# A change to a kernel

A Trainium2 kernel in Tile. Each change is traced through the code before it is run; then its result is given, and at the end why.

## The inputs

From the reference program:

~~~python
D_MODEL = 1024
BATCH = 1
SEQ = 256
DEPTH = 2
N_MIXERS = 2
N_CONV_LAYERS = (DEPTH + 1) // 2
N_ATTN_LAYERS = DEPTH // 2
N_HEADS = 16
HEAD_DIM = D_MODEL // N_HEADS
MOBA_BLOCK = 256
MOBA_TOP_K = 3
Q_CHUNK = 64
CONV_WIDTH = 31
D_FF = 4 * D_MODEL
N_MOD = 6
EPS = 1e-6
kernel_name = "hybrid_conv_moba_adaln_trunk"
_drawn_inputs = setup_inputs
def setup_inputs(seed: int = 0) -> dict:
    key = jax.random.key(seed)
    ks = iter(jax.random.split(key, 32))
    nrm = lambda shape, s: jax.random.normal(next(ks), shape, jnp.float32) * s
    D = D_MODEL
    return {
        "x": nrm((BATCH, SEQ, D), 1.0),
        "c": nrm((BATCH, D), 1.0),
        "ada_w": nrm((DEPTH, D, N_MOD * D), 0.5 * D ** -0.5),
        "ada_b": nrm((DEPTH, N_MOD * D), 0.02),
        "mix_norm_g": 1.0 + nrm((DEPTH, D), 0.1),
        "mlp_norm_g": 1.0 + nrm((DEPTH, D), 0.1),
        "conv_w_in": nrm((N_CONV_LAYERS, D, 2 * D), D ** -0.5),
        "conv_b_in": nrm((N_CONV_LAYERS, 2 * D), 0.02),
        "conv_dw": nrm((N_CONV_LAYERS, CONV_WIDTH, D), CONV_WIDTH ** -0.5),
        "conv_dw_b": nrm((N_CONV_LAYERS, D), 0.02),
        "conv_ln_g": 1.0 + nrm((N_CONV_LAYERS, D), 0.1),
        "conv_ln_b": nrm((N_CONV_LAYERS, D), 0.02),
        "conv_w_out": nrm((N_CONV_LAYERS, D, D), D ** -0.5),
        "conv_b_out": nrm((N_CONV_LAYERS, D), 0.02),
        "attn_w_qkv": nrm((N_ATTN_LAYERS, D, 3 * D), D ** -0.5),
        "attn_q_norm_g": 1.0 + nrm((N_ATTN_LAYERS, HEAD_DIM), 0.1),
        "attn_k_norm_g": 1.0 + nrm((N_ATTN_LAYERS, HEAD_DIM), 0.1),
        "attn_w_o": nrm((N_ATTN_LAYERS, D, D), D ** -0.5),
        "mlp_w1": nrm((DEPTH, D, D_FF), D ** -0.5),
        "mlp_w2": nrm((DEPTH, D_FF, D), D_FF ** -0.5),
    }
def setup_inputs(seed=0):
    import zlib
    import numpy as np
    out = dict(_drawn_inputs(seed))
    spreads = {}
    factors = {'conv_b_in': 8.0,
     'conv_dw_b': 7.632,
     'conv_ln_b': 8.0,
     'conv_b_out': 8.0,
     'attn_q_norm_g': 8.0,
     'attn_k_norm_g': 6.435}
    for name, (base, spread) in spreads.items():
        noise = np.random.default_rng([zlib.crc32(name.encode()), seed]).standard_normal(out[name].shape)
        drawn = base * np.exp(spread * noise) if base else spread * noise
        out[name] = __import__('jax').numpy.asarray(drawn.astype(out[name].dtype))
    for name, factor in factors.items():
        out[name] = (out[name] * factor).astype(out[name].dtype)
    return out
~~~

## The kernel

This version passes the check below. Parts that the changes do not touch are left out, as marked.

~~~python
from contextlib import ExitStack
import concourse.bass as bass
import concourse.tile as tile
from concourse import mybir
from concourse.masks import make_identity
from concourse._compat import with_exitstack
F32 = mybir.dt.float32
F32R = mybir.dt.float32r
I32 = mybir.dt.int32
AF = mybir.ActivationFunctionType
OP = mybir.AluOpType
AX = mybir.AxisListType
P = 128
S = 256
D = 1024
KT = D // P
FF = 4096
H = 16
DH = 64
TAPS = 31
EPS = 1e-6
NE = S + 2
POOL_KT = 3
PE_CONV = (2, 3, 4, 5, 6, 7)
@with_exitstack
def trunk(ctx, tc, x, c, ada_w, ada_b, mix_g, mlp_g, w_in, b_in, dw, dw_b, ln_g, ln_b, w_out, b_out,
          w_qkv, qn_g, kn_g, w_o, w1, w2, out):
    nc = tc.nc
    sy, act, dve, pool, pe = nc.sync, nc.scalar, nc.vector, nc.gpsimd, nc.tensor
    const = ctx.enter_context(tc.tile_pool(name="const", bufs=1))
    wp = ctx.enter_context(tc.tile_pool(name="wp", bufs=3))
    work = ctx.enter_context(tc.tile_pool(name="work", bufs=3))
    small = ctx.enter_context(tc.tile_pool(name="small", bufs=4))
    mmp = ctx.enter_context(tc.tile_pool(name="mmp", bufs=4, space=bass.MemoryType.PSUM))
    axp = ctx.enter_context(tc.tile_pool(name="axp", bufs=3, space=bass.MemoryType.PSUM))
    dram = ctx.enter_context(tc.tile_pool(name="dram", bufs=2, space=bass.MemoryType.DRAM))
    def aux(name):
        return axp.tile([P, 512], F32, name=name, tag="ax")
    def aux1(name):
        return axp.tile([P, 512], F32, name=name, tag="a1", bufs=1)
    def mm_bank(name):
        return mmp.tile([P, 512], F32, name=name, tag="mm")
    cctx = ExitStack()
    cp = cctx.enter_context(tc.tile_pool(name="conv", bufs=1))
    sctx = ExitStack()
    sp = sctx.enter_context(tc.tile_pool(name="start", bufs=1))
    ident = const.tile([P, P], F32, name="ident")
    make_identity(nc, ident)
    VEC, cols = {}, {}
    def v128(ap):
        return ap.rearrange("l (n p) -> (l n) p", p=P)
    def stage(name, parts, eng):
        rows = sp.tile([P, P], F32, name=name + "r")
        at = 0
        for nm, ap, n in parts:
            if ap.shape[-1] == P:
                eng.dma_start(rows[at:at + n, :], ap)
            else:
                for h in range(2):
                    eng.dma_start(rows[at:at + 1, h * DH:(h + 1) * DH], ap)
            VEC[nm] = (name, at)
            at += n
        return rows[:at]
    def stage_t(name, rows):
        n = rows.shape[0]
        ps = aux1("vt")
        pe.transpose(ps[:, :n], rows, ident[:n, :n])
        cols[name] = const.tile([P, n], F32, name=name)
        dve.tensor_copy(cols[name], ps[:, :n])
    def V(name, i=0, n=1):
        t, at = VEC[name]
        return cols[t][:, at + i:at + i + n]
    rows_a = stage("va", [("c", v128(c), 8)], sy)
    warm = small.tile([P, 1], F32, name="warm")
    dve.memset(warm, 0.0)
    act.activation(warm, warm, AF.Sigmoid)
    rows_b = stage("vb", [("mix", v128(mix_g), 16), ("adab", v128(ada_b), 96)], act)
    cond = const.tile([P, KT, 32], F32, name="cond")
    dve.memset(cond, 0.0)
    stage_t("va", rows_a)
    csig = small.tile([P, KT], F32, name="csig")
# ... lines 82 to 92 stand in the diff
    sel = const.tile([P, 32], F32, name="sel")
    dve.tensor_add(sel, ident[:, 0:32], ident[:, 32:64])
    dve.tensor_add(sel, sel, ident[:, 64:96])
    dve.tensor_add(sel, sel, ident[:, 96:128])
    xT = const.tile([P, KT, S], F32, name="xT")
    xh = const.tile([P, KT, NE], F32R, name="xh")
    xl = const.tile([P, KT, NE], F32R, name="xl")
    pool.memset(xh[:, :, S:].bitcast(F32), 0.0)
    pool.memset(xl[:, :, S:].bitcast(F32), 0.0)
    rs_ext = const.tile([P, NE], F32, name="rs_ext")
    dve.memset(rs_ext, 1.0)
    mod = const.tile([P, 2, 6, KT], F32, name="mod")
    gm = const.tile([P, 2, 2, KT], F32, name="gm")
    def rsqrt(v, n):
        y = small.tile([P, 16], F32, name="rsq_y", tag="rsq_y")[:, :n]
        t = small.tile([P, 16], F32, name="rsq_t", tag="rsq_t")[:, :n]
        i = small.tile([P, 16], I32, name="rsq_i", tag="rsq_i")[:, :n]
        dve.tensor_scalar(i, v.bitcast(I32), 1, None, op0=OP.logical_shift_right)
        dve.tensor_scalar(y.bitcast(I32), i, -1.0, float(0x5F3759DF), op0=OP.mult, op1=OP.add)
        for _ in range(3):
            dve.tensor_mul(t, y, y)
            dve.scalar_tensor_tensor(t, t, -0.5, v, op0=OP.mult, op1=OP.mult)
            dve.scalar_tensor_tensor(y, t, 1.5, y, op0=OP.add, op1=OP.mult)
        return y
    def raw():
        return wp.tile([P, 2048], F32, name="raw", bufs=5)
    def load(src):
        r = raw()
        sy.dma_start(r, src)
        return r
    def split(r, pool_kt=POOL_KT):
        wh = wp.tile([P, 2048], F32R, name="wh")
        wl = wp.tile([P, 2048], F32R, name="wl")
        act.copy(wh, r)
        m = 256 * (8 - pool_kt)
        dve.tensor_sub(wl[:, :m], r[:, :m], wh[:, :m].bitcast(F32))
        if pool_kt:
            pool.tensor_tensor(wl[:, m:], r[:, m:], wh[:, m:].bitcast(F32), op=OP.subtract)
        return wh, wl
    def wview(w, a):
        return w.rearrange("p (a b) -> p a b", a=a)
    def kmajor(src):
        return src.rearrange("(k p) n -> p k n", p=P)
    def mm3(ps, wh, wl, ah, al, start, stop, **kw):
        pe.matmul(ps, wh, ah, start=start, stop=False, **kw)
        pe.matmul(ps, wh, al, start=False, stop=False, **kw)
        pe.matmul(ps, wl, ah, start=False, stop=stop, **kw)
    def ada_finish(l, v, i0, rs):
        n = rs.shape[1] // P
        ps = aux1("adac")
        for i in range(n):
            pe.matmul(ps[:, i:i + 1], rs[:, i * P:(i + 1) * P], ones1, start=True, stop=True)
        m = mod[:, l, v, i0:i0 + n]
        dve.tensor_add(m, ps[:, :n], V("adab", 48 * l + 8 * v + i0, n))
# ... lines 147 to 186 stand in the diff
        for i in range(0, KT, 2):
            ps = aux("xtp")
            for j in range(2):
                for t in range(2):
                    pe.transpose(ps[:, j * S + t * P:j * S + (t + 1) * P], xt[:, t, (i + j) * P:(i + j + 1) * P], ident)
            act.copy(xT[:, i:i + 2, :].rearrange("p a b -> p (a b)"), ps)
        ps = aux("r0b")
        for t in range(2):
            pe.transpose(ps[:, t * P:(t + 1) * P], r0[:, t:t + 1].to_broadcast([P, P]), ident)
# ... lines 196 to 209 stand in the diff
            pe.matmul(ps[:, 32 * i:32 * i + 32], Dr[:, i, :], ident[:32, :32], start=True, stop=True)
        dve.tensor_copy(dq.rearrange("p a b -> p (a b)"), ps[:, :256])
        ps = aux1("dwp")
        for i in range(KT):
# ... lines 214 to 239 stand in the diff
        for q in range(8):
            for g in range(4):
                pe.matmul(ps[32 * g:32 * g + 32, :S], W[:, g, q, :], G[:, g, 4 * q:4 * q + S],
                          start=(q == 0), stop=(q == 7), tile_position=(0, 32 * g))
        act.activation(vT[:, i, :], ps[:, :S], AF.Identity, bias=V("dw_b", i))
    def conv_dve(i):
        u, v = UT[i], vT[:, i, :]
        dve.tensor_scalar(v, u[:, 0:S], dwT[:, i, 0:1], V("dw_b", i), op0=OP.mult, op1=OP.add)
        for t in range(1, TAPS):
# ... lines 249 to 351 stand in the diff
    def norm_shift(l, v):
        sh = mod[:, l, v, :]
        act.copy(xh[:, :, S], sh)
        dve.tensor_sub(xl[:, :, S], sh, xh[:, :, S].bitcast(F32))
    def norm_scale(acc):
        ps = aux("nss")
        for t in range(2):
            pe.matmul(ps[:, t:t + 1], acc[:, t * P:(t + 1) * P], onesD[:, 0:1], start=True, stop=True)
        v = small.tile([P, 2], F32, name="nv")
        dve.tensor_scalar(v, ps[:, :2], EPS, None, op0=OP.add)
        r = rsqrt(v, 2)
        ps = aux("nrs")
        for t in range(2):
            pe.transpose(ps[:, t * P:(t + 1) * P], r[:, t:t + 1].to_broadcast([P, P]), ident)
        dve.tensor_copy(rs_ext[:, :S], ps[:, :S])
    def kouter(src, ah, al, gate, l, m, between=None):
        banks = [mm_bank("ko") for _ in range(4)]
# ... lines 369 to 380 stand in the diff
        norm_shift(l, 3)
        for n in range(KT):
            dve.scalar_tensor_tensor(xT[:, n, :], o8[n], gate[:, n:n + 1], xT[:, n, :], op0=OP.mult, op1=OP.add)
# ... lines 384 to 391 stand in the diff
        def fill():
            for f in slots.pop(0) if slots else ():
                f()
        with tc.tile_pool(name=f"mlp{l}", bufs=1) as mp:
            sh = mp.tile([P, FF // P, S], F32R, name="sh")
            sl = mp.tile([P, FF // P, S], F32R, name="sl")
            for b in range(FF // 256):
                wh, wl = split(load(kmajor(w1[l, :, b * 256:(b + 1) * 256])), 5 if l == 0 else 4)
                for j in range(2):
                    f = 2 * b + j
                    ps = mm_bank("m1")
                    for k in range(KT):
# ... lines 404 to 410 stand in the diff
                    act.activation(s, s, AF.Square)
                    dve.tensor_copy(sh[:, f, :], s)
                    dve.tensor_sub(sl[:, f, :], s, sh[:, f, :].bitcast(F32))
                fill()
            acc = work.tile([P, S], F32, name="acc", bufs=2)
            for b in range(D // 256):
                ps = mm_bank("m2")
                for kc in range(4):
                    wh, wl = split(load(kmajor(w2[l, kc * D:(kc + 1) * D, b * 256:(b + 1) * 256])), 5 if l == 0 else 4)
                    for j in range(2):
                        for k in range(KT):
                            o = 256 * k + P * j
                            kk = kc * KT + k
                            mm3(ps[:, j * S:(j + 1) * S], wh[:, o:o + P], wl[:, o:o + P], sh[:, kk, :], sl[:, kk, :],
                                start=(kk == 0 and j == 0), stop=(kk == FF // P - 1), skip_group_check=True)
                    fill()
                for j in range(2):
                    n = 2 * b + j
                    dve.scalar_tensor_tensor(xT[:, n, :], ps[:, j * S:(j + 1) * S], mod[:, l, 5, n:n + 1], xT[:, n, :],
                                             op0=OP.mult, op1=OP.add)
                    if l == 0:
                        norm_prep(1, 0, n, acc)
                if l == 1:
                    po = aux("ot")
                    for j in range(2):
# ... lines 436 to 442 stand in the diff
            if l == 0:
                norm_shift(1, 0)
                norm_scale(acc)
    seq = [(0, 5), (1, 1), (1, 0), (1, 2), (1, 4)]
    seq = [lambda l=l, v=v, q=q: ada_dve(l, v, q) for l, v in seq for q in range(4)]
    slots = [[] for _ in range(32)]
    for n, f in enumerate(seq):
        slots[n * 30 // len(seq)].append(f)
    mlp(0, slots)
    with tc.tile_pool(name="attn", bufs=1) as ap:
        dist = ap.tile([P, 384], F32, name="dist")
        pool.iota(dist[:, 0:128], pattern=[[1, 128]], base=0, channel_multiplier=-1, allow_small_or_imprecise_dtypes=True)
        pool.iota(dist[:, 128:384], pattern=[[1, 256]], base=-128, channel_multiplier=-1,
                  allow_small_or_imprecise_dtypes=True)
        for a, w, base in ((0, 128, 0), (128, 256, 128)):
            pool.affine_select(dist[:, a:a + w], dist[:, a:a + w], pattern=[[-1, w]], base=base, channel_multiplier=1,
                               compare_op=OP.is_ge, fill=-1e30)
        slopes = ap.tile([P, H], F32, name="slopes")
        for h in range(H):
            pool.memset(slopes[:, h:h + 1], 2.0 ** (-8.0 * (h + 1) / H))
        oh = ap.tile([P, KT, S], F32R, name="oh")
        ol = ap.tile([P, KT, S], F32R, name="ol")
        qt = (slice(0, 128), slice(128, 384))
        def heads4(b, tx):
            q = [ap.tile([P, S], F32, name="q", bufs=4) for _ in range(2)]
            k = [ap.tile([P, S], F32, name="k", bufs=4) for _ in range(2)]
            v = [ap.tile([P, S], F32, name="v", bufs=4) for _ in range(2)]
            st = aux("st")
            for z, dst in ((0, q), (1, k)):
                for j in range(2):
# ... lines 473 to 484 stand in the diff
            kb = aux("kb")
            for n in range(4):
                pe.transpose(kb[:, n * P:(n + 1) * P], rb[:, 2 * n:2 * n + 2, :].rearrange("p a b -> p (a b)"), ident)
            for j in range(2):
                dve.scalar_tensor_tensor(k[j], k[j], gqk, kb[:, j * S:(j + 1) * S], op0=OP.mult, op1=OP.mult)
            pvt = aux("pvt")
            for j in range(2):
                t = tx[2, j]
                dve.tensor_scalar(v[j], t[:, :S], t[:, S:S + 1], None, op0=OP.add)
                for tt in range(2):
                    pe.transpose(pvt[:, (2 * j + tt) * P:(2 * j + tt + 1) * P], v[j][:, tt * P:(tt + 1) * P], ident)
            vt = ap.tile([P, 4, P], F32, name="vt", bufs=2)
            act.copy(vt.rearrange("p a b -> p (a b)"), pvt)
            po = None
            for j in range(2):
                for h in range(2):
                    hs = slice(h * DH, (h + 1) * DH)
                    hd = 4 * b + 2 * j + h
                    bias = ap.tile([P, 384], F32, name="bias", bufs=3)
                    pool.tensor_tensor(bias, dist, slopes[:, hd:hd + 1].to_broadcast([P, 384]), op=OP.mult)
                    ss = aux("ss")
                    pe.matmul(ss[:, 0:128], q[j][hs, 0:128], k[j][hs, 0:128], start=True, stop=False,
                              skip_group_check=True)
                    pe.matmul(ss[:, 128:384], q[j][hs, 128:256], k[j][hs, 0:256], start=False, stop=True,
                              skip_group_check=True)
                    p = ap.tile([P, 384], F32, name="p", bufs=4)
                    mx = small.tile([P, 2], F32, name="mx")
                    sm = small.tile([P, 2], F32, name="sm")
                    for tt in range(2):
                        o = 4 * j + 2 * tt + h
                        dve.scalar_tensor_tensor(p[:, qt[tt]], ss[:, qt[tt]], r[:, o:o + 1], bias[:, qt[tt]],
                                                 op0=OP.mult, op1=OP.add)
                        dve.tensor_reduce(mx[:, tt:tt + 1], p[:, qt[tt]], axis=AX.X, op=OP.max, negate=True)
                        act.activation(p[:, qt[tt]], p[:, qt[tt]], AF.Exp, bias=mx[:, tt:tt + 1],
                                       accum_out=sm[:, tt:tt + 1])
                    dve.reciprocal(sm, sm)
                    for tt in range(2):
                        dve.tensor_scalar(p[:, qt[tt]], p[:, qt[tt]], sm[:, tt:tt + 1], None, op0=OP.mult)
                    pt = aux("pt")
                    for n in range(3):
                        pe.transpose(pt[:, n * P:(n + 1) * P], p[:, n * P:(n + 1) * P], ident)
                    pT = ap.tile([P, 384], F32, name="pT", bufs=3)
                    act.copy(pT, pt[:, :384])
                    if po is None:
                        po = aux1("po")
                    oc = po[hs, j * S:(j + 1) * S]
                    pe.matmul(oc, vt[:, 2 * j, hs], pT[:, 0:256], start=(j == 0), stop=False, skip_group_check=True)
                    pe.matmul(oc[:, 128:256], vt[:, 2 * j + 1, hs], pT[:, 256:384], start=False, stop=True,
                              skip_group_check=True)
                i = 2 * b + j
                act.copy(oh[:, i, :], po[:, j * S:(j + 1) * S])
                dve.tensor_sub(ol[:, i, :], po[:, j * S:(j + 1) * S], oh[:, i, :].bitcast(F32))
        for b in range(4):
            tx = {}
            for z in range(3):
                wh, wl = split(load(kmajor(w_qkv[0, :, z * D + b * 256:z * D + (b + 1) * 256])), 5)
                for j in range(2):
                    ps = mm_bank("qkv")
                    for k in range(KT):
                        o = 256 * k + P * j
                        mm3(ps[:, :NE], wh[:, o:o + P], wl[:, o:o + P], xh[:, k, :], xl[:, k, :],
                            start=(k == 0), stop=(k == KT - 1))
                    t = ap.tile([P, NE], F32, name="tqkv", bufs=8)
                    dve.tensor_mul(t, ps[:, :NE], rs_ext)
                    tx[z, j] = t
            heads4(b, tx)
            ada_dve(1, 3, b)
        kouter(w_o[0], oh, ol, mod[:, 1, 2, :], 1, 1)
    mlp(1, [[lambda q=q: ada_dve(1, 5, q)] for q in range(4)])
_INS = ["x", "c", "ada_w", "ada_b", "mix_norm_g", "mlp_norm_g", "conv_w_in", "conv_b_in", "conv_dw", "conv_dw_b",
        "conv_ln_g", "conv_ln_b", "conv_w_out", "conv_b_out", "attn_w_qkv", "attn_q_norm_g", "attn_k_norm_g",
        "attn_w_o", "mlp_w1", "mlp_w2"]
_OUTS = [((1, 256, 1024), "float32")]
def kernel(**inputs):
    import numpy as np
    import concourse.bacc as bacc
    from concourse.bass_utils import run_bass_kernel_spmd
    nc = bacc.Bacc("TRN2", target_bir_lowering=False, num_devices=1)
    arrays, args = {}, []
    for name in _INS:
        a = np.ascontiguousarray(inputs[name])
        arrays[f"in_{name}_dram"] = a
        args.append(nc.dram_tensor(f"in_{name}_dram", a.shape, mybir.dt.from_np(a.dtype), kind="ExternalInput").ap())
    for i, (shape, dtype) in enumerate(_OUTS):
        args.append(nc.dram_tensor(f"out_{i}_dram", shape, mybir.dt.from_np(np.dtype(dtype)), kind="ExternalOutput").ap())
# ... lines 570 to 573 left out
~~~

## The check

Each version is built for the chip and then run in the instruction-level simulator with its race detector on. The run must end, and the outputs must be finite and agree with the reference within bounds. A version can fail by a data race, a semaphore race, a deadlock, NaN or inf, wrong values, a read of memory that it has not written, or a refusal by the build. The simulator fills memory that was never written with NaN and refuses most reads of bytes that still belong to an earlier tile. Tile gives a tile its slot at its first write; tiles of one tag take their slots in the order in which the code first writes them, while other ready work may be reordered; a deadlock over slots is found when the kernel is built. The race detector takes semaphore waits and drains, with what follows from them, as order. Queue order serves between TensorE's matmuls and transposes, except in the row-tile case below; on another engine it does not order a compute instruction's write after an earlier compute instruction's read, whatever the distance. It also counts as data races, when nothing orders them, two engines on one PSUM bank and 32-partition quadrant, reads included; two matmuls from different row tiles of one tiling mode into one bank and quadrant; and two Pool instructions in which different Q7 cores both read or both write the same 16 partitions, the cores being counted from each operand's start partition. A wait on an engine's compute instruction covers its earlier compute instructions. Most reads of SBUF or PSUM bytes last written under another tensor's name are refused, padding included.

## Change 1, to the kernel above

~~~diff
--- before.py
+++ after.py
@@ -82,11 +82,15 @@
     act.activation(csig, V("c", 0, KT), AF.Sigmoid)
     dve.tensor_mul(cond[:, :, 0], V("c", 0, KT), csig)
     stage_t("vb", rows_b)
+    ones4 = const.tile([P, P], F32, name="ones4")
+    dve.memset(ones4, 1.0 / 512)
     ones1 = const.tile([P, 1], F32, name="ones1")
     dve.memset(ones1, 1.0)
     onesD = const.tile([P, P], F32, name="onesD")
     dve.memset(onesD, 1.0 / D)
-    hsel = const.tile([P, 2], F32, name="hsel")
+    sel4 = const.tile([P, 4], F32, name="sel4")
+    dve.tensor_copy(sel4, ident[:, 0:P:32])
+    hsel = const.tile([P, 32], F32, name="hsel")
     dve.memset(hsel, 0.0)
     for h in range(2):
         dve.memset(hsel[h * DH:(h + 1) * DH, h:h + 1], 1.0 / DH)
@@ -147,40 +151,80 @@
         if v in (1, 4):
             g = V("mix" if v == 1 else "mlp", 8 * l + i0, n)
             dve.scalar_tensor_tensor(gm[:, l, v // 4, i0:i0 + n], m, 1.0, g, op0=OP.add, op1=OP.mult)
-    def ada_load(l, v, q):
-        return load(kmajor(ada_w[l, :, v * D + q * 256:v * D + (q + 1) * 256]))
-    def ada_pe(l, parts, tiles=None):
+    def ada_store(l, v, i0, n, ps):
+        m = mod[:, l, v, i0:i0 + n]
+        b = V("adab", 48 * l + 8 * v + i0, n)
+        if len(ps.shape) == 3:
+            dve.tensor_add(m.rearrange("p (a b) -> p a b", a=ps.shape[1]), ps,
+                           b.rearrange("p (a b) -> p a b", a=ps.shape[1]))
+        else:
+            dve.tensor_add(m, ps, b)
+        if v in (1, 4):
+            g = V("mix" if v == 1 else "mlp", 8 * l + i0, n)
+            dve.scalar_tensor_tensor(gm[:, l, v // 4, i0:i0 + n], m, 1.0, g, op0=OP.add, op1=OP.mult)
+    def ada_q(l, v, q, r):
+        r = wview(r, KT)
         ps = aux("ada")
-        for n, (v, q) in enumerate(parts):
-            r = wview(tiles[n] if tiles else ada_load(l, v, q), KT)
-            for k in range(KT):
-                g = k % 4
-                pe.matmul(ps[32 * g:32 * g + 32, 256 * n:256 * n + 256], cond[:, k, :], r[:, k, :], start=(k < 4),
-                          stop=(k >= 4), tile_position=(0, 32 * g), skip_group_check=True)
-        rs = work.tile([P, 512], F32, name="ada_s", bufs=2)
-        act.copy(rs, ps)
-        for n, (v, q) in enumerate(parts):
-            ada_finish(l, v, 2 * q, rs[:, 256 * n:256 * n + 256])
-    dve_acc = {}
-    def ada_dve(l, v, q):
-        r = wview(ada_load(l, v, q), KT)
-        if q % 2 == 0:
-            dve_acc[l, v] = work.tile([P, 512], F32, name="ada_a", bufs=2)
-        a = dve_acc[l, v][:, 256 * (q % 2):256 * (q % 2) + 256]
-        dve.tensor_scalar(a, r[:, 0, :], cond[:, 0, 0:1], None, op0=OP.mult)
-        for k in range(1, KT):
-            dve.scalar_tensor_tensor(a, r[:, k, :], cond[:, k, 0:1], a, op0=OP.mult, op1=OP.add)
-        if q % 2 == 1:
-            ada_finish(l, v, 2 * (q - 1), dve_acc[l, v])
+        for k in range(KT):
+            g = k % 4
+            pe.matmul(ps[32 * g:32 * g + 32, 0:256], cond[:, k, :], r[:, k, :], start=(k < 4), stop=(k >= 4),
+                      tile_position=(0, 32 * g), skip_group_check=True)
+        rs = work.tile([P, 256], F32, name="ada_s", bufs=2)
+        act.copy(rs, ps[:, :256])
+        pc = aux1("adac")
+        for i in range(2):
+            pe.matmul(pc[:, i:i + 1], rs[:, i * P:(i + 1) * P], ones1, start=True, stop=True)
+        ada_store(l, v, 2 * q, 2, pc[:, :2])
+    def gemv4(ps, vec32, r, first, last):
+        for g in range(4):
+            pe.matmul(ps[32 * g:32 * g + 32, 0:256], vec32, r[:, 256 * g:256 * g + 256], start=first, stop=last,
+                      tile_position=(0, 32 * g), skip_group_check=True)
+    def gemv4_cols(ps):
+        rs = work.tile([P, 256], F32, name="ada_s", bufs=2)
+        act.copy(rs, ps[:, :256])
+        pc = aux1("adac")
+        for i in range(2):
+            pe.matmul(pc[:, 4 * i:4 * i + 4], rs[:, i * P:(i + 1) * P], sel4, start=True, stop=True)
+        return pc[:, :8].rearrange("p (i g) -> p g i", i=2)
+    ada_ps = {}
+    def ada_load(l, v, kp):
+        return load(kmajor(ada_w[l, 2 * kp * P:(2 * kp + 2) * P, v * D:(v + 1) * D]))
+    def ada_pe(l, v, kp):
+        r = ada_load(l, v, kp)
+        if kp == 0:
+            ada_ps[l, v] = aux("ada")
+        for j in range(2):
+            gemv4(ada_ps[l, v], cond[:, 2 * kp + j, :], r[:, 1024 * j:1024 * j + 1024],
+                  kp == 0 and j == 0, kp == 3 and j == 1)
+        if kp == 3:
+            ada_store(l, v, 0, KT, gemv4_cols(ada_ps[l, v]))
+    def ada_dve(l, v, kp):
+        r = ada_load(l, v, kp)
+        if kp == 0:
+            ada_ps[l, v] = work.tile([P, D], F32, name="ada_a", bufs=2)
+        for c0 in (0, 512):
+            a = ada_ps[l, v][:, c0:c0 + 512]
+            for j in range(2):
+                k = 2 * kp + j
+                w = r[:, 1024 * j + c0:1024 * j + c0 + 512]
+                if k == 0:
+                    dve.tensor_scalar(a, w, cond[:, k, 0:1], None, op0=OP.mult)
+                else:
+                    dve.scalar_tensor_tensor(a, w, cond[:, k, 0:1], a, op0=OP.mult, op1=OP.add)
+        if kp == 3:
+            pc = aux1("adac")
+            for i in range(KT):
+                pe.matmul(pc[:, i:i + 1], ada_ps[l, v][:, i * P:(i + 1) * P], ones1, start=True, stop=True)
+            ada_store(l, v, 0, KT, pc[:, :KT])
     xnT = cp.tile([P, KT, S], F32, name="xnT")
     dq = cp.tile([P, KT, 32], F32, name="dq")
     dwT = cp.tile([P, KT, TAPS], F32, name="dwT")
-    vT = cp.tile([P, KT, S], F32, name="vT")
+    vT = None
     def start_x(xt):
         ssq = small.tile([P, 2], F32, name="ssq0")
-        junk = sp.tile([P, D], F32, name="junk")
+        junk = xnT.rearrange("p k s -> p (k s)")
         for t in range(2):
-            act.activation(junk, xt[:, t], AF.Square, accum_out=ssq[:, t:t + 1])
+            act.activation(junk[:, t * D:(t + 1) * D], xt[:, t], AF.Square, accum_out=ssq[:, t:t + 1])
         v0 = small.tile([P, 2], F32, name="v0")
         dve.tensor_scalar(v0, ssq, 1.0 / D, EPS, op0=OP.mult, op1=OP.add)
         r0 = rsqrt(v0, 2)
@@ -196,14 +240,14 @@
         for i in range(KT):
             dve.tensor_mul(xnT[:, i, :], xT[:, i, :], ps[:, :S])
     def conv_consts():
-        Dr = sp.tile([32, KT, P], F32, name="Dr")
+        Dr = sp.tile([32, KT, P], F32, name="Dr", tag="dw")
         pool.memset(Dr, 0.0)
         for g in range(4):
             for j in range(4):
                 n = 8 if j < 3 else 7
                 src = dw[0, j:j + 4 * (n - 1) + 1:4, :].rearrange("q (i c) -> q i c", c=P)
                 act.dma_start(Dr[8 * g:8 * g + n, :, 32 * j:32 * j + 32], src[:, :, 32 * g:32 * g + 32])
-        dwr = sp.tile([TAPS, D], F32, name="dwr")
+        dwr = sp.tile([TAPS, D], F32, name="dwr", tag="dw")
         pool.dma_start(dwr, dw[0])
         ps = aux1("dqp")
         for i in range(KT):
@@ -214,26 +258,22 @@
             pe.transpose(ps[:, TAPS * i:TAPS * (i + 1)], dwr[:, i * P:(i + 1) * P], ident[:TAPS, :TAPS])
         dve.tensor_copy(dwT.rearrange("p a b -> p (a b)"), ps[:, :KT * TAPS])
     UT = {}
-    def conv_tile(i, psa, psg):
+    def glu(i, psa, psg, ba, bg):
         sg = cp.tile([P, S], F32, name="sg", bufs=3)
-        act.activation(sg, psg, AF.Sigmoid, bias=V("b_in", 8 + i))
-        if i in PE_CONV:
-            u = cp.tile([P, 288], F32, name="u", bufs=3)
-        else:
-            u = cp.tile([P, 288], F32, name=f"u{i}")
-        pool.memset(u[:, 0:TAPS - 1], 0.0)
-        dve.scalar_tensor_tensor(u[:, TAPS - 1:TAPS - 1 + S], psa, V("b_in", i), sg, op0=OP.add, op1=OP.mult)
-        if i not in PE_CONV:
-            UT[i] = u
-            return
+        act.activation(sg, psg, AF.Sigmoid, bias=bg)
+        UT[i] = cp.tile([P, 288], F32, name=f"u{i}")
+        pool.memset(UT[i][:, 0:TAPS - 1], 0.0)
+        dve.scalar_tensor_tensor(UT[i][:, TAPS - 1:TAPS - 1 + S], psa, ba, sg, op0=OP.add, op1=OP.mult)
+    def conv_pe(i):
+        u = UT[i]
         du = dram.tile([P, 288], F32, name="du")
         sy.dma_start(du[:, :286], u[:, :286])
-        G = cp.tile([P, 4, 284], F32, name="G", bufs=2)
+        G = vp.tile([P, 4, 284], F32, name="G", bufs=2)
         pool.memset(G[96:128, :, 283:284], 0.0)
         for j in range(4):
             w = 284 if j < 3 else 283
             sy.dma_start(G[32 * j:32 * j + 32, :, :w], du.rearrange("(g c) x -> c g x", g=4)[:, :, j:j + w])
-        W = cp.tile([P, 4, 8, 32], F32, name="W", bufs=2)
+        W = vp.tile([P, 4, 8, 32], F32, name="W", bufs=2)
         pool.tensor_tensor(W, dq[:, i].rearrange("p (g q) -> p g q", g=4)[:, :, :, None].to_broadcast([P, 4, 8, 32]),
                            sel[:, None, None, :].to_broadcast([P, 4, 8, 32]), op=OP.mult)
         ps = aux("cv")
@@ -249,103 +289,145 @@
             dve.scalar_tensor_tensor(v, u[:, t:t + S], dwT[:, i, t:t + 1], v, op0=OP.mult, op1=OP.add)
     banks = [mm_bank("ci") for _ in range(4)]
     half = [b[:, j * S:(j + 1) * S] for b in banks for j in range(2)]
-    xt = sp.tile([P, 2, D], F32, name="xt")
-    at0 = {0: [ada_load(0, 1, 0)]}
-    sy.dma_start(xt, x[0].rearrange("(t p) d -> p t d", p=P))
-    at0[0].append(ada_load(0, 0, 0))
-    start_x(xt)
-    def load_in(kp):
-        r = raw()
+    xt = sp.tile([P, 2, D], F32, name="xt", tag="xt")
+    def load_q(v, q):
+        return load(kmajor(ada_w[0, :, v * D + q * 256:v * D + (q + 1) * 256]))
+    def load_in(kp, hf):
+        r = sp.tile([P, 2048], F32, name="keep", bufs=4) if hf == 0 else raw()
         for j in range(2):
             sy.dma_start(r[:, 1024 * j:1024 * j + 1024].rearrange("p (a n) -> p a n", a=2),
-                         w_in[0, (2 * kp + j) * P:(2 * kp + j + 1) * P, :].rearrange("p (a n) -> p a n", a=2)[:, :, :512])
+                         w_in[0, (2 * kp + j) * P:(2 * kp + j + 1) * P, :].rearrange("p (a n) -> p a n", a=2)
+                         [:, :, 512 * hf:512 * hf + 512])
         return r
-    def mod_h(kp):
-        ada_pe(0, ((1, kp), (0, kp)), at0[kp])
-        for i in (2 * kp, 2 * kp + 1):
-            h = cp.tile([P, S], F32, name="h", bufs=3)
-            dve.tensor_scalar(h, xnT[:, i, :], gm[:, 0, 0, i:i + 1], mod[:, 0, 0, i:i + 1], op0=OP.mult, op1=OP.add)
-            act.copy(xh[:, i, :S], h)
-            dve.tensor_sub(xl[:, i, :S], h, xh[:, i, :S].bitcast(F32))
-    mod_h(0)
+    def put_h(i, shift):
+        h = sp.tile([P, S], F32, name="h", bufs=3)
+        dve.tensor_scalar(h, xnT[:, i, :], gm[:, 0, 0, i:i + 1], shift, op0=OP.mult, op1=OP.add)
+        act.copy(xh[:, i, :S], h)
+        dve.tensor_sub(xl[:, i, :S], h, xh[:, i, :S].bitcast(F32))
+    def in_mm(kp, wh, wl, outs):
+        for n in (0, 4, 1, 5, 2, 6, 3, 7):
+            for j in range(2):
+                i = 2 * kp + j
+                o = 1024 * j + n * P
+                mm3(outs[n], wh[:, o:o + P], wl[:, o:o + P], xh[:, i, :S], xl[:, i, :S],
+                    start=(i == 0 and n % 2 == 0), stop=(i == KT - 1), skip_group_check=True)
+    zero = const.tile([P, 1], F32, name="zero")
+    dve.memset(zero, 0.0)
+    keep, rq = [], []
+    rq.append(load_q(1, 0))
+    sy.dma_start(xt, x[0].rearrange("(t p) d -> p t d", p=P))
+    start_x(xt)
+    def scale_h(q):
+        ada_q(0, 1, q, rq[q])
+        for i in (2 * q, 2 * q + 1):
+            put_h(i, zero)
+    scale_h(0)
     for kp in range(4):
-        wh, wl = split(load_in(kp), 0 if kp < 2 else POOL_KT)
+        keep.append(load_in(kp, 0))
+        wh, wl = split(keep[kp], 0 if kp < 2 else POOL_KT)
         if kp < 3:
-            at0[kp + 1] = [ada_load(0, v, kp + 1) for v in (1, 0)]
-            mod_h(kp + 1)
-        for j in range(2):
-            i = 2 * kp + j
-            for n in range(8):
-                o = 1024 * j + n * P
-                mm3(half[n], wh[:, o:o + P], wl[:, o:o + P], xh[:, i, :S], xl[:, i, :S],
-                    start=(i == 0 and n % 2 == 0), stop=(i == KT - 1), skip_group_check=True)
+            rq.append(load_q(1, kp + 1))
+            scale_h(kp + 1)
+        in_mm(kp, wh, wl, half)
         if kp == 1:
             rows_c = stage("vc", [("b_in", v128(b_in), 16), ("dw_b", v128(dw_b), 8), ("ln_g", v128(ln_g), 8),
                                   ("ln_b", v128(ln_b), 8), ("b_out", v128(b_out), 8), ("mlp", v128(mlp_g), 16),
                                   ("qn", qn_g, 1), ("kn", kn_g, 1)], pool)
             stage_t("vc", rows_c)
             conv_consts()
-    sctx.close()
+    ev = sp.tile([P, 8, S], F32, name="ev", tag="xt")
+    for b in range(4):
+        (act.copy if b % 2 else dve.tensor_copy)(ev[:, 2 * b:2 * b + 2, :].rearrange("p a b -> p (a b)"), banks[b])
+    banks = [mm_bank("ci") for _ in range(4)]
+    half2 = [b[:, j * S:(j + 1) * S] for b in banks for j in range(2)]
+    shp = cp.tile([P, KT, 32], F32, name="shp")
+    pool.memset(shp, 0.0)
+    psb = aux("shw")
+    rq = [load_q(0, 0)]
+    def shift_h(q):
+        ada_q(0, 0, q, rq[q])
+        for i in (2 * q, 2 * q + 1):
+            put_h(i, mod[:, 0, 0, i:i + 1])
+        dve.tensor_copy(shp[:, 2 * q:2 * q + 2, 0], mod[:, 0, 0, 2 * q:2 * q + 2])
+    shift_h(0)
+    for kp in range(4):
+        wh, wl = split(load_in(kp, 1))
+        if kp < 3:
+            rq.append(load_q(0, kp + 1))
+            shift_h(kp + 1)
+        in_mm(kp, wh, wl, half2)
+        for j in range(2):
+            gemv4(psb, shp[:, 2 * kp + j, :], keep[kp][:, 1024 * j:1024 * j + 1024],
+                  kp == 0 and j == 0, kp == 3 and j == 1)
     gqk = const.tile([P, 1], F32, name="gqk")
     dve.scalar_tensor_tensor(gqk, V("qn"), DH ** -0.5, V("kn"), op0=OP.mult, op1=OP.mult)
+    bias0 = const.tile([P, 2, 2, 2], F32, name="bias0")
+    pc = gemv4_cols(psb).rearrange("p (a g) i -> p a g i", a=2)
+    for a in range(2):
+        dve.tensor_add(bias0[:, a], pc[:, a], V("b_in", 8 * a, 4).rearrange("p (g i) -> p g i", g=2))
+    bias0 = bias0.rearrange("p a g i -> p a (g i)")
     for i in range(4):
-        conv_tile(i, half[i], half[4 + i])
-    for i in range(4, 8):
-        r = raw()
-        for a in range(2):
-            sy.dma_start(r.rearrange("p (k a n) -> p k a n", k=KT, a=2)[:, :, a, :],
-                         kmajor(w_in[0, :, a * D + i * P:a * D + (i + 1) * P]))
-        wh, wl = split(r)
-        ps = mm_bank("ci")
-        for k in range(KT):
-            for a in range(2):
-                o = 256 * k + P * a
-                mm3(ps[:, a * S:(a + 1) * S], wh[:, o:o + P], wl[:, o:o + P], xh[:, k, :S], xl[:, k, :S],
-                    start=(k == 0 and a == 0), stop=(k == KT - 1), skip_group_check=True)
-        conv_tile(i, ps[:, 0:S], ps[:, S:2 * S])
-    for v in (2, 4):
-        for n in range(2):
-            ada_pe(0, ((v, 2 * n), (v, 2 * n + 1)))
-    gb = const.tile([P, KT], F32, name="gb")
-    dve.tensor_mul(gb, mod[:, 0, 2, :], V("b_out", 0, 8))
+        glu(i, ev[:, i, :], ev[:, 4 + i, :], bias0[:, 0, i:i + 1], bias0[:, 1, i:i + 1])
+    sctx.close()
+    vp = cctx.enter_context(tc.tile_pool(name="convw", bufs=1))
+    vT = vp.tile([P, KT, S], F32, name="vT")
     for i in range(KT):
-        dve.tensor_scalar(xT[:, i, :], xT[:, i, :], gb[:, i:i + 1], None, op0=OP.add)
+        if i >= 4:
+            glu(i, half2[i - 4], half2[i], V("b_in", i), V("b_in", 8 + i))
+        if i in PE_CONV:
+            conv_pe(i)
     for i in range(KT):
         if i not in PE_CONV:
             conv_dve(i)
     order = list(PE_CONV) + [i for i in range(KT) if i not in PE_CONV]
     mps = aux("mean")
-    for n, i in enumerate(order):
-        pe.matmul(mps[:, :S], onesD, vT[:, i, :], start=(n == 0), stop=(n == KT - 1))
+    for n, i in enumerate(order[:4]):
+        pe.matmul(mps[:, :S], ones4, vT[:, i, :], start=(n == 0), stop=(n == 3))
+    m0 = vp.tile([P, S], F32, name="m0")
+    act.copy(m0, mps[:, :S])
     vps = aux("var")
     for n, i in enumerate(order):
-        dve.tensor_sub(vT[:, i, :], vT[:, i, :], mps[:, :S])
-        sq = cp.tile([P, S], F32, name="sq", bufs=3)
+        dve.tensor_sub(vT[:, i, :], vT[:, i, :], m0)
+        sq = vp.tile([P, S], F32, name="sq", bufs=3)
         act.activation(sq, vT[:, i, :], AF.Square)
-        for t in range(2):
-            pe.matmul(vps[:, t:t + 1], sq[:, t * P:(t + 1) * P], onesD[:, 0:1], start=(n == 0 and t == 0),
-                      stop=(n == KT - 1), skip_group_check=True)
-    vv = small.tile([P, 2], F32, name="vv")
-    dve.tensor_scalar(vv, vps[:, :2], EPS, None, op0=OP.add)
-    rl = rsqrt(vv, 2)
+        for z, src in enumerate((vT[:, i, :], sq)):
+            for t in range(2):
+                pe.matmul(vps[:, 2 * z + t:2 * z + t + 1], src[:, t * P:(t + 1) * P], onesD[:, 0:1],
+                          start=(n == 0 and t == 0 and z == 0), stop=(n == KT - 1), skip_group_check=True)
+    vv = small.tile([P, 8], F32, name="vv")
+    dve.tensor_scalar(vv[:, :4], vps[:, :4], EPS, None, op0=OP.add)
+    dve.tensor_copy(vv[:, 0:2], vps[:, 0:2])
+    dve.tensor_mul(vv[:, 4:6], vv[:, 0:2], vv[:, 0:2])
+    dve.tensor_sub(vv[:, 6:8], vv[:, 2:4], vv[:, 4:6])
+    rl = rsqrt(vv[:, 6:8], 2)
     rps = aux("rps")
     for t in range(2):
-        pe.transpose(rps[:, t * P:(t + 1) * P], rl[:, t:t + 1].to_broadcast([P, P]), ident)
+        pe.transpose(rps[:, t * P:(t + 1) * P], vv[:, t:t + 1].to_broadcast([P, P]), ident)
+    for t in range(2):
+        pe.transpose(rps[:, S + t * P:S + (t + 1) * P], rl[:, t:t + 1].to_broadcast([P, P]), ident)
     lp = cctx.enter_context(tc.tile_pool(name="lnout", bufs=1))
     yh = lp.tile([P, KT, S], F32R, name="yh")
     yl = lp.tile([P, KT, S], F32R, name="yl")
     for i in range(KT):
-        dve.tensor_mul(vT[:, i, :], vT[:, i, :], rps[:, :S])
+        dve.tensor_sub(vT[:, i, :], vT[:, i, :], rps[:, :S])
+        dve.tensor_mul(vT[:, i, :], vT[:, i, :], rps[:, S:])
         act.activation(vT[:, i, :], vT[:, i, :], AF.Silu, bias=V("ln_b", i), scale=V("ln_g", i))
         dve.tensor_copy(yh[:, i, :], vT[:, i, :])
         dve.tensor_sub(yl[:, i, :], vT[:, i, :], yh[:, i, :].bitcast(F32))
+    for v in (2, 4):
+        for kp in range(4):
+            ada_pe(0, v, kp)
+    gb = const.tile([P, KT], F32, name="gb")
+    dve.tensor_mul(gb, mod[:, 0, 2, :], V("b_out", 0, 8))
+    for i in range(KT):
+        dve.tensor_scalar(xT[:, i, :], xT[:, i, :], gb[:, i:i + 1], None, op0=OP.add)
     def norm_prep(l, m, i, acc):
         if i == 0:
             act.activation(acc, xT[:, i, :], AF.Square)
         else:
             q = work.tile([P, S], F32, name="nsq")
             act.activation(q, xT[:, i, :], AF.Square)
-            dve.tensor_add(acc, acc, q)
+            pool.tensor_tensor(acc, acc, q, op=OP.add)
         g = gm[:, l, m, i:i + 1]
         act.activation(xh[:, i, :S], xT[:, i, :], AF.Copy, scale=g)
         dve.scalar_tensor_tensor(xl[:, i, :S], xT[:, i, :], g, xh[:, i, :S].bitcast(F32), op0=OP.mult, op1=OP.subtract)
@@ -369,12 +451,12 @@
         o8 = [b[:, j * S:(j + 1) * S] for b in banks for j in range(2)]
         for kp in range(4):
             wh, wl = split(load(kmajor(src[2 * kp * P:(2 * kp + 2) * P, :])))
-            for j in range(2):
+            nj = [(n, j) for j in range(2) for n in range(8)] if kp < 3 else [(n, j) for n in range(8) for j in range(2)]
+            for n, j in nj:
                 i = 2 * kp + j
-                for n in range(8):
-                    o = 1024 * j + n * P
-                    mm3(o8[n], wh[:, o:o + P], wl[:, o:o + P], ah[:, i, :], al[:, i, :],
-                        start=(i == 0 and n % 2 == 0), stop=(i == KT - 1), skip_group_check=True)
+                o = 1024 * j + n * P
+                mm3(o8[n], wh[:, o:o + P], wl[:, o:o + P], ah[:, i, :], al[:, i, :],
+                    start=(i == 0 and n % 2 == 0), stop=(i == KT - 1), skip_group_check=True)
         if between:
             between()
         acc = work.tile([P, S], F32, name="acc", bufs=2)
@@ -384,8 +466,8 @@
             norm_prep(l, m, n, acc)
         norm_scale(acc)
     def ada_late():
-        for n in range(2):
-            ada_pe(0, ((3, 2 * n), (3, 2 * n + 1)))
+        for kp in range(4):
+            ada_pe(0, 3, kp)
     kouter(w_out[0], yh, yl, mod[:, 0, 2, :], 0, 1, ada_late)
     cctx.close()
     def mlp(l, slots):
@@ -404,7 +486,7 @@
                         o = 256 * k + P * j
                         mm3(ps[:, :NE], wh[:, o:o + P], wl[:, o:o + P], xh[:, k, :], xl[:, k, :],
                             start=(k == 0), stop=(k == KT - 1))
-                    t = mp.tile([P, NE], F32, name="tx", bufs=4)
+                    t = mp.tile([P, NE], F32, name="tx", bufs=3)
                     dve.tensor_mul(t, ps[:, :NE], rs_ext)
                     s = mp.tile([P, S], F32, name="s2", bufs=4)
                     act.activation(s, t[:, :S], AF.Relu, bias=t[:, S:S + 1])
@@ -436,7 +518,7 @@
                         for t in range(2):
                             pe.transpose(po[:, t * 256 + j * P:t * 256 + (j + 1) * P],
                                          xT[:, 2 * b + j, t * P:(t + 1) * P], ident)
-                    o = mp.tile([P, 512], F32, name="ot", bufs=2)
+                    o = mp.tile([P, 512], F32, name="ot", bufs=1)
                     act.copy(o, po)
                     sy.dma_start(out[0, :, b * 256:(b + 1) * 256].rearrange("(t p) n -> p t n", p=P),
                                  o.rearrange("p (t n) -> p t n", t=2))
@@ -473,12 +555,18 @@
                     t = tx[z, j]
                     sq = ap.tile([P, S], F32, name="asq", bufs=4)
                     act.activation(sq, t[:, :S], AF.Square, bias=t[:, S:S + 1])
-                    for tt in range(2):
-                        o = 8 * z + 4 * j + 2 * tt
-                        pe.matmul(st[:, o:o + 2], sq[:, tt * P:(tt + 1) * P], hsel, start=True, stop=True)
+                    g = 2 * z + j
+                    pe.matmul(st[32 * g:32 * g + 32, :S], hsel, sq, start=True, stop=True, tile_position=(0, 32 * g),
+                              skip_group_check=True)
                     dve.tensor_scalar(dst[j], t[:, :S], t[:, S:S + 1], None, op0=OP.add)
+            sr = ap.tile([P, S], F32, name="sr", bufs=2)
+            act.copy(sr, st[:, :S])
+            st = aux("stt")
+            for tt in range(2):
+                pe.transpose(st[:, tt * P:(tt + 1) * P], sr[:, tt * P:(tt + 1) * P], ident)
             vs = small.tile([P, 16], F32, name="vs")
-            dve.tensor_scalar(vs, st[:, :16], EPS, None, op0=OP.add)
+            dve.tensor_scalar(vs.rearrange("p (g t h) -> p t g h", g=4, t=2),
+                              st[:, :S].rearrange("p (t g h) -> p t g h", t=2, g=4)[:, :, :, 0:2], EPS, None, op0=OP.add)
             r = rsqrt(vs, 16)
             rb = ap.tile([P, 8, DH], F32, name="rb", bufs=2)
             dve.tensor_copy(rb, r[:, 8:16, None].to_broadcast([P, 8, DH]))
~~~

### Trace

1. The diff, in order.
 - Constants: `ones4` (1/512), `sel4` (four identity columns), `hsel` widened to [P,32].
 - Ada code: `ada_store`, `ada_q`, `gemv4`, `gemv4_cols`; `ada_pe` and `ada_dve` regrouped by k; tag `ada_a` now [P,1024], `ada_s` [P,256].
 - `start_x`: `junk` becomes a view of `xnT`. `Dr` and `dwr` share tag `dw`, bufs 1.
 - `glu`/`conv_pe` replace `conv_tile`; u0..u7 are all kept; `G`, `W`, `vT`, `sq` move to pool `vp`.
 - Input projection in two passes: `keep`, `ev` on tag `xt`, `half2`, `shp`, `psb`, `bias0`.
 - LayerNorm: provisional mean `m0`, then mean and square in `vps`.
 - `norm_prep` adds on Pool; `kouter` reorders its last kp; `tx` bufs 3, `ot` bufs 1; attention `st` uses column tiles, then `sr` and `stt`.

2. `gemv4` and `gemv4_cols`. `vec32` holds its vector in column 0 and zeros in 1..31: `cond` by `dve.memset(cond, 0.0)`, `shp` by `pool.memset(shp, 0.0)`. Row 32g of the bank gets columns 256g..256g+255. Four M=32 outputs fill all 128 partitions, so `act.copy(rs, ps[:, :256])` reads only written data. `sel4` picks rows 0, 32, 64, 96, so `pc[:, 4*i+g]` is channel 256g+128i+c, tile 2g+i. The view `p (i g) -> p g i` flattens to 2g+i, matching `mod`. `start=first` falls once per quadrant and `tile_position` changes only the column, so no row tiles differ. In `pc` the second `start=True` clears bits, not data, as the Trainium skill's PSUM page states, and nothing accumulates there.

3. `ada_q`: k=0..3 start quadrants 0..3, k=4..7 add to them. The rows beside 32g are zero, so the `ones1` sum is the full product. `ada_dve`: kp=0, j=0 writes, the seven other k add, kp=3 sums partitions into 8 columns. `seq` and `ada_dve(1, 3, b)` run kp 0..3 in order. Both hold.

4. Can the shared `dw` slot deadlock? `pool.dma_start(dwr, dw[0])` needs Dr released, and Dr's last readers are the `dqp` matmuls, which stand later in the code. Those need Dr's memset, the Activation-queue DMAs and the `a1` bank, never dwr. On PE they precede the dwr transposes. The chain memset, DMAs, matmuls, release, dwr has no cycle.

5. Two-pass projection. `load_in(kp, 0)` puts a-columns 0..511 and gate columns 0..511 in each 1024 block, so `half[0..3]` are tiles 0..3 and `half[4..7]` their gates. In `in_mm` n=0 starts bank 0 before n=1, n=4 starts bank 2 before n=5, n=2 bank 1, n=6 bank 3. At i=0 each odd n finds clear bits and overwrites; n=0's j=1 matmul adds before n=1 and nothing clears afterwards. The last trip stops at i=7.
 Pass one uses xn·gm + `zero`; the missing term is shift·W, formed in `psb` from `keep`. Four keep buffers serve four kp. Groups g=0,1 are a-tiles 0..3 and g=2,3 the gates, as `p (a g) i -> p a g i` splits them; `b_in` at 8a+0..3 matches. Tiles 4..7 use the shifted h and plain `b_in`.

6. Slots. The second four `mm` banks wait for `ev` copies of all 512 columns per bank. `ev` waits for `xt`, whose readers are in `start_x`. `psb` is first written at kp=0 and holds one of three `ax` banks while `ada` turns over in the rest. The first write of each rewritten `xh[:, i, :S]` is a tracked write after the pass-one matmuls. `glu(0..3)` reads `ev` before `sctx.close()`, and `vp` opens after it, so pools nest.

7. Does any read meet old bytes? `junk` writes both halves of `xnT` under the same tensor, and `tensor_mul` later overwrites all eight tiles. u columns 0..29 are zeroed and 30..285 written; the DMA copies 286. G's j=3 reads 3..285 and its last column is zeroed; the deepest read is 28+256=284. Dr is covered by its memset, and dwr is read on its 31 written rows.

8. Space in bytes. const about 30048, wp 90112, work 2048+8192+2048+3072=15360, small 2048: 137568. MLP adds 65536+3·1056+4096+2048=74848, total 212416. The limit of about 208 KiB is about 212,800. The same count for the former kernel is 212768, so the peak falls. Start: cp 23520 and sp 49664 give 210752. Attention adds 68416, well below. PSUM remains 4+3+1 banks.

9. LayerNorm. `order[:4]` is tiles 2..5, 512 channels, so 1/512 gives `m0`. `vps` starts only at n=0, z=0, t=0; columns 1..3 overwrite first and add afterwards. `vv[:, 0:2]` is replaced by the mean without EPS, 4:6 is its square, 6:8 is E[y²]+EPS−mean². `rps` holds mean in 0..255 and inverse deviation in 256..511; subtract then multiply is correct. `gb` enters xT only after xnT was formed and before kouter's update.

10. Attention. g=2z+j takes quadrants 0..3; `hsel` columns 2..31 are zero, so `sr` is fully defined. After transposing, column 128t+32g+h is the statistic; the destination index 4g+2t+h equals the former 8z+4j+2tt+h. All 16 columns of `vs` are written.

11. Does Pool break `acc`? Operands are SBUF, full 128 partitions, so each core meets its own 16. The in-place chain is a read after write that Tile tracks, and `norm_scale` depends on the last. kouter's last kp has no start, so its order is free. One `ot` buffer serializes with the output DMA only.

12. The riskiest new access is the `dw` slot handover, closed by the dqp matmuls needing nothing of dwr; next is the MLP space, closed by the byte sum. No fault stands, so a pass is expected, with the residue in builder limits near the top of SBUF.

Verdict before the run: it passes the check (chance of passing: 88 in 100).

### Result

The version passed the check.

## Why change 1 passed

A near version deadlocked:

~~~text
DeadlockException: Deadlock detected!
Tile adac_727 (needed by I-728, InstMatmult from kernel.py::176) is waiting for a slot of tag 'a1' of pool 'axp' (bufs=1); all of that tag's slots are held by shw_589.
Tile raw_1522 (needed by I-1523, InstDMACopy from kernel.py::125) is waiting for a slot of tag 'raw' (without tag= or offset=, a tile's tag is its name) of pool 'wp' (bufs=5); all of that tag's slots are held by raw_1464, raw_1475, raw_1485, raw_1495, raw_1511.
If the tiles on a line above must be live at the same time, raise bufs= for their tag or give some of them another tag.
  line 658, in kernel: with tile.TileContext(nc) as tc:
~~~

From that version to this one:

~~~diff
--- before.py
+++ after.py
@@ -343,5 +343,5 @@
     shp = cp.tile([P, KT, 32], F32, name="shp")
     pool.memset(shp, 0.0)
-    psb = aux1("shw")
+    psb = aux("shw")
     rq = [load_q(0, 0)]
     def shift_h(q):
~~~

The tightest place is the shift pass. `psb` stays live from its first `gemv4` at kp=0 until `gemv4_cols(psb)` after kp=3. In between, `shift_h(2)` and `shift_h(3)` each call `ada_q`, which takes `pc = aux1("adac")`. Tag `a1` has bufs=1.

In the near version `psb = aux1("shw")` occupied that one slot. The message says so: `adac_727` waits on `a1`, held by `shw_589`. The cycle closes through data. `gemv4` for kp=2 reads `shp`, written from `mod` by `shift_h(2)`, whose `ada_store` needs that very `adac`. So `psb` could not finish and release. The `raw_1522` line, five `raw` slots held, is likely the loads piling up behind it.

Here `psb = aux("shw")` sits in tag `ax` with three slots. `ps = aux("ada")` in `ada_q` turns over in the other two, and each `adac` frees `a1` after `ada_store`. `gemv4_cols` takes `a1` only when the four shift trips are done.

The rule, from the message and the stated slot behaviour: a tile held across a loop must not fill a tag which that loop needs in order to finish it. The deadlock was found at build, so the near version has no program.

On a chip. No chip run of this version is shown, and a pass in the simulator leaves that open.

The trace in hindsight. Step 6 decided it: `psb` "holds one of three `ax` banks while `ada` turns over in the rest". It did not say that `adac` uses the single `a1` slot inside the same loop, which is the other half of why the tag matters, and step 12 ranked the `dw` handover and MLP space above it. The byte sums recount: 137568 shared, 212416 for the MLP, 210752 at the start, 68416 for attention, 212768 before. The pass settles the doubt about builder limits near the top of SBUF, and the `dw` handover. No deciding step rested on a left-out line.

To carry over. When a change keeps a PSUM accumulator open across a loop, list every tile of its tag that the loop body writes before the accumulator can finish, and check that the tag has a slot beyond the held one.
